# A change to a kernel

A Trainium2 kernel in Tile. Each change is traced through the code before it is run; then its result is given, and at the end why.

## The inputs

From the reference program:

~~~python
D_MODEL = 1024
BATCH = 1
SEQ = 256
DEPTH = 2
N_MIXERS = 2
N_NSA_LAYERS = (DEPTH + N_MIXERS - 1) // N_MIXERS
N_SSD_LAYERS = DEPTH // N_MIXERS
NSA_HEADS = 16
NSA_HEAD_DIM = 64
NSA_KV_GROUPS = 4
NSA_HEADS_PER_GROUP = NSA_HEADS // NSA_KV_GROUPS
COMP_BLOCK = 32
COMP_STRIDE = 16
COMP_HIDDEN = 256
SEL_BLOCK = 64
N_SELECT = 16
N_LOCAL_BLOCKS = 2
WINDOW = 512
N_BRANCHES = 3
WIN_Q_BLOCK = 128
SEL_Q_BLOCK = 16
NSA_Q_DIM = NSA_HEADS * NSA_HEAD_DIM
NSA_KV_DIM = NSA_KV_GROUPS * NSA_HEAD_DIM
NSA_PROJ_DIM = NSA_Q_DIM + 2 * N_BRANCHES * NSA_KV_DIM + NSA_HEADS * N_BRANCHES
SSD_EXPAND = 2
SSD_D_INNER = SSD_EXPAND * D_MODEL
SSD_HEAD_DIM = 64
SSD_HEADS = SSD_D_INNER // SSD_HEAD_DIM
SSD_GROUPS = 4
SSD_STATE = 128
SSD_CONV = 4
SSD_CHUNK = 128
SSD_CONV_DIM = SSD_D_INNER + 2 * SSD_GROUPS * SSD_STATE
SSD_PROJ_DIM = SSD_D_INNER + SSD_CONV_DIM + SSD_HEADS
FFN_HIDDEN = 2816
FFN_CONV = 3
RMS_EPS = 1e-6
NEG_INF = -1e30
SEL_FORCE = 1e9
DEPTH_2 = 1
CHUNK = 64
def setup_inputs(seed=0):
    out = dict(first_inputs(seed))
    for name, value in second_inputs(seed + 1).items():
        if name != "x":
            out[name + "_2"] = value
    return out
def setup_inputs(seed=0):
    import zlib
    import numpy as np
    out = dict(_drawn_inputs(seed))
    spreads = {}
    factors = {'ssd_conv_b': 2.93,
     'ssd_d': 3.053,
     'mem_norm_2': 35.19,
     'norm_pre_mix_2': 3.568,
     'norm_post_mix_2': 6.568,
     'norm_pre_ffn_2': 14.532,
     'norm_post_ffn_2': 91.483,
     'gdn_out_norm_2': 75.183}
    for name, (base, spread) in spreads.items():
        noise = np.random.default_rng([zlib.crc32(name.encode()), seed]).standard_normal(out[name].shape)
        drawn = base * np.exp(spread * noise) if base else spread * noise
        out[name] = __import__('jax').numpy.asarray(drawn.astype(out[name].dtype))
    for name, factor in factors.items():
        out[name] = (out[name] * factor).astype(out[name].dtype)
    return out
~~~

## The kernel

This version passes the check below. Parts that the changes do not touch are left out, as marked.

~~~python
from collections import deque
from contextlib import ExitStack, contextmanager
import numpy as np
import concourse.bass as bass
import concourse.bacc as bacc
import concourse.tile as tile
from concourse import mybir
F32 = mybir.dt.float32
F32R = mybir.dt.float32r
BF16 = mybir.dt.bfloat16
AF = mybir.ActivationFunctionType
ALU = mybir.AluOpType
AX = mybir.AxisListType
PSUM = bass.MemoryType.PSUM
P = 128
S = 256
D = 1024
KT = D // P
FFN = 2816
NPAIR = FFN // P
# ... lines 21 to 26 stand in the diff
STAGES = ("nsa", "ffn0", "ssd", "ffn1", "gdn", "ffn2")
# ... lines 28 to 33 stand in the diff
BF = (1.7, 1.8, 2.5, 0.0, 1.5, 1.2, 1.5, 1.3, 1.2, 1.5, 2.5, 1.5, 1.5, 2.5, 1.5, 1.5, 1.5, 1.5)
GF = (5.0, 5.3, 2.2, 0.0, 1.3, 0.0, 3.8, 0.0, 0.0, 5.2, 5.7, 2.6, 1.3, 0.0, 0.6, 0.0, 0.0, 0.8, 0.0, 2.5, 0.0, 0.0, 5.3, 0.9, 2.0, 0.3, 0.0, 9.0, 15.1, 28.2, 3.0, 6.1, 0.0, 0.0, 1.3, 0.2, 2.3, 0.9, 1.8, 0.0, 0.5, 0.9, 0.0, 1.3, 0.7, 1.3, 0.0, 0.0, 0.0, 4.0, 2.1, 1.2, 1.3, 0.0, 1.0, 0.0, 0.3, 1.2, 0.0, 0.0, 2.1, 9.5, 0.0, 19.3)
W_POOL = ()
W_AHEAD = 62
TAP = 9
TAPG = 0
LEAD_N = 108
# ... lines 41 to 49 left out
POOL_E = 1
# ... lines 51 to 57 left out
    cols, at = [], 0
# ... lines 59 to 70 left out
    same = (i[:, None] // 64 == i[None, :] // 64).astype(np.float32)
# ... lines 72 to 97 left out
PARAM_COLS = {}
DBG = None
def _pack_params(inp):
    cols, at = [], 0
# ... lines 102 to 113 left out
    def rows(v):
# ... lines 115 to 197 left out
class X:
    def __init__(self):
        self.hi, self.lo = [], []
        self.r = self.rb = self.tail = None
class Net:
# ... lines 203 to 206 left out
        self.cp = pool("cp", 1)
        self.wp = pool("wp", W_BUFS)
        self.xp = pool("xp", 1)
        self.np_ = pool("np", 2)
# ... lines 211 to 216 left out
        self.hold = ()
        self.rest = False
        self.pool_lo = 0
        self.lead = 0
        self.before_pool = None
        self.last = self.squared = ()
        self.stage = 0
        self.paces = deque()
    def tail(self, what, n):
        full = [self.cp.tile([P, KT * 48], dt, tag=f"tail{i}", name=self.nm("tail")) for i, dt in enumerate((F32, F32R, F32R))]
        raw, hi, lo = [v[:, :KT * n].rearrange("p (k n) -> p k n", k=KT) for v in full]
        self.nc.sync.dma_start(full[0][:, :KT * n], self.ap[what])
        return raw, hi, lo, full[0]
    def nm(self, s):
        self.n += 1
        return f"{s}_{self.n}"
    def bank(self, kind="b"):
        if kind == "acc":
            return self.pa.tile([P, 512], F32, tag="acc", name=self.nm("acc"))
        return self.pb.tile([P, 512], F32, tag=kind, name=self.nm(kind))
# ... lines 237 to 239 left out
    def pc(self, name, i=0, n=1):
        o, first = PARAM_COLS[name] + i, PARAM_COLS["rest"]
        return self.par0[:, o:o + n] if o < first else self.par[:, o - first:o - first + n]
    def mm(self, out, lhsT, rhs, start=True, stop=True):
        n = 1
        for v in rhs.shape[1:]:
            n *= v
        m = 1
        for v in lhsT.shape[1:]:
            m *= v
        one = max(m, n) / 2400 + 0.002 if lhsT.dtype != F32 else 2 * max(m * 2, n * 2) / 2400 + 0.004
        self.pe += one
        self.nc.tensor.matmul(out, lhsT, rhs, start=start, stop=stop, skip_group_check=True)
    def tr(self, out, in_):
        self.pe += 0.107
        n = in_.shape[0]
        self.nc.tensor.transpose(out, in_, self.c("ident", n)[:, :n])
    def add(self, label, gen):
        self.q.append((label, gen))
    def fill(self, us):
        goal = self.pe + us
        while self.q and self.pe < goal:
            self._step()
# ... lines 263 to 274 left out
        before, self.lead = self.lead, lead
# ... lines 276 to 278 left out
    def run(self, gen):
        for _ in gen:
            pass
# ... lines 282 to 288 left out
    def split(self, src, hi, lo, lo_engine=None):
        self.nc.scalar.activation(hi, src, AF.Copy)
        return (lo_engine or self.nc.vector).tensor_sub(lo, src, hi.bitcast(F32))
    def raw(self, name, s):
        raw = self.wp.tile([P, SLAB], F32, tag="raw", name=self.nm("raw"), bufs=RAW_BUFS)
        self.nc.sync.dma_start(raw, self.ap[name][s])
        return raw
    def slab(self, name, s):
        raw = self.raw(name, s)
        return [self.halves(raw[:, c * 1024:c * 1024 + 1024]) for c in range(2)]
    def first_slabs(self, name, tail, src):
        nc = self.nc
        raws = [self.wp.tile([P, SLAB], F32, tag="raw", name=self.nm("raw"), bufs=RAW_BUFS) for _ in range(2)]
        ws = [[self.pair() for _ in range(2)] for _ in range(2)]
        nc.sync.dma_start(self.par0, self.ap["params"][:, :self.par0.shape[1]])
        for k in range(0, KT, 2):
# ... lines 305 to 308 left out
            if k == 0 and tail is not None:
                tail = self.tail(*tail)
# ... lines 311 to 318 left out
        return [self.wp.tile([P, 1024], F32R, tag=f"w{e}", name=self.nm(f"w{e}")) for e in ("hi", "lo")]
    def halves(self, raw):
        hi, lo = self.pair()
        self.nlo += 1
        with self.after(*self.hold) as st:
            st.enter_context(self.tc.high_priority(offset=W_AHEAD))
            pool = self.pool_lo and self.nlo % self.pool_lo == 0
            if pool and self.before_pool is not None:
                st.enter_context(self.tc.issue_after(self.before_pool.ins))
            self.split(raw, hi, lo, self.nc.gpsimd if pool else None)
        return hi, lo
    def wk(self, w, k, cs):
        return [t.rearrange("p (k c) -> p k c", k=4)[:, k % 4, cs] for t in w[k // 4]]
    def mm3(self, ps, whi, wlo, xhi, xlo, start, stop):
        self.mm(ps, whi, xhi, start, False)
        self.mm(ps, whi, xlo, False, False)
        self.mm(ps, wlo, xhi, False, stop)
    def up(self, name, s, x, evac, tok=False):
        w = self.slab(name, s)
        ps = self.bank("u")
        for c in range(2):
            cs = slice(c * P, c * P + P)
# ... lines 341 to 349 left out
    def down(self, w, accs, y, first, last, tts=(0, 1)):
        for tt in tts:
            ts = slice(tt * P, tt * P + P)
            for half in range(2):
                cs = slice(512 * half, 512 * half + 512)
                self.mm3(accs[2 * tt + half], y[0][:, ts], y[1][:, ts], w[0][:, cs], w[1][:, cs], first, last)
                yield 2 * tt + half
    def stat(self, ps, sq, first, last, ones=None):
        for tt in range(2):
            self.mm(ps[:, tt:tt + 1], sq[:, tt * P:tt * P + P], self.ones_d if ones is None else ones,
                    first and tt == 0, last and tt == 1)
    def rpow(self, ps, gain=1.0, eps=EPS, pool=None):
        nc = self.nc
        pool = pool or self.np_
        ms = pool.tile([P, 2], F32, tag="ms", name=self.nm("ms"))
        self.mean = nc.vector.tensor_scalar(ms, ps[:, :2], eps, None, op0=ALU.add)
        r = pool.tile([P, 2], F32, tag="rs", name=self.nm("rs"), bufs=3)
        self.before_pool = nc.gpsimd.tensor_tensor(r, ms, self.mhalf.to_broadcast([P, 2]), op=ALU.pow)
        if gain != 1.0:
            nc.vector.tensor_scalar(r, r, gain, None, op0=ALU.mult)
        return r
    def warm(self, n):
        ps = self.bank("u") if n else None
        for _ in range(n):
            self.mm(ps[:, :P], self.ones, self.ones)
    def rbank(self, r):
        pr = self.bank()
        for tt in range(2):
            self.mm(pr[:, tt * P:tt * P + P], r[:, tt:tt + 1].to_broadcast([P, P]), self.c("ident"))
        return pr
    @contextmanager
    def after(self, *instructions):
        with ExitStack() as st:
            for ins in instructions:
                st.enter_context(self.tc.issue_after(ins.ins))
            yield st
    @contextmanager
    def urgent(self):
        E = mybir.EngineType
        with self.tc.manual_schedule(engines={E.Activation, E.DVE, E.Pool}), self.tc.high_priority(offset=URGENT):
            yield
    def gains(self, pool, tag="gains"):
        self.gain_row = pool.tile([P, D], F32, tag=tag, name=self.nm("gains"))
# ... lines 393 to 404 stand in the diff
                            junk = self.np_.tile([P, 512], F32, tag="psq", name=self.nm("psq"), bufs=2)
                            self.squared = nc.scalar.activation(junk, accs[half], AF.Square, scale=1 / 32, accum_out=ss[:, half:half + 1])
            one = slice(tt, tt + 1)
            with self.urgent():
                t1 = []
                for half in range(2):
                    t1.append(self.np_.tile([P, 512], F32, tag="t1", name=self.nm("t1"), bufs=4))
                    nc.vector.tensor_tensor(t1[half], accs[2 * tt + half], self.gain_row[:, 512 * half:512 * half + 512], op=ALU.mult)
                nc.vector.scalar_tensor_tensor(ms[:, one], ss[:, 2 * tt:2 * tt + 1], EPS, ss[:, 2 * tt + 1:2 * tt + 2], op0=ALU.add, op1=ALU.add)
                nc.gpsimd.tensor_tensor(r[:, one], ms[:, one], self.mhalf, op=ALU.pow)
# ... lines 415 to 475 stand in the diff
            return nc.scalar.activation(h, src[k // 2][:, k % 2], AF.Copy, scale=self.pc(gain, k))
        def second(k):
            l = self.xp.tile([P, S], F32R, tag=f"xlo{k}", name=self.nm("xlo"))
            x.lo.append(l)
            dve = nc.vector.scalar_tensor_tensor(l, src[k // 2][:, k % 2], self.pc(gain, k), x.hi[k].bitcast(F32), op0=ALU.mult, op1=ALU.subtract)
            sq = self.np_.tile([P, S], F32, tag="sq" if k else "sqs", name=self.nm("sq"), bufs=3 if k else 1)
            nc.scalar.activation(sq, src[k // 2][:, k % 2], AF.Square)
            sqs.append(sq)
            if k:
                pool = nc.gpsimd.tensor_add(sqs[0], sqs[0], sq)
                if k == KT - 1:
# ... lines 487 to 501 stand in the diff
            for k in range(KT):
                self.mm3(ps[:n, :S], tail[1][:, k], tail[2][:, k], x.hi[k], x.lo[k], k == 0, k == KT - 1)
                yield
            flat = tail[3][:n, :S]
            nc.scalar.activation(flat, ps[:n, :S], AF.Copy)
            yield
            x.tail = ps[:, S:]
            for tt in range(2):
                self.tr(x.tail[:, 64 * tt:64 * tt + n], flat[:, tt * P:tt * P + P])
        rest = tails()
        with self.urgent():
            for k in range(KT if left is None else 0):
                first(k)
                if k % 2 == 0:
                    prepare(k)
                self.hold = second(k),
# ... lines 518 to 543 stand in the diff
            then(x)
        self.fill(BF[3 * self.stage])
        if left is None:
            self.stat(st, sqs[0], True, True)
# ... lines 548 to 566 stand in the diff
        return p
    def conv(self, u, p, w, i, taps, bias=None, pool=None):
        nc = self.nc
        col = lambda t: self.pc(w, i * taps + t)
        if bias is None:
            nc.scalar.activation(u, p, AF.Copy, scale=col(taps - 1))
        else:
            nc.scalar.activation(u, p, AF.Identity, scale=col(taps - 1), bias=self.pc(bias, i))
        if pool is not None:
            nc.scalar.activation(pool, p, AF.Copy, scale=col(taps - 2))
            nc.gpsimd.tensor_add(u[:, 1:], u[:, 1:], pool[:, :S - 1])
        for sh in range(1 if pool is None else 2, taps):
            nc.vector.scalar_tensor_tensor(u[:, sh:], p[:, :S - sh], col(taps - 1 - sh), u[:, sh:], op0=ALU.mult, op1=ALU.add)
    def silu2(self, out, u, th):
        self.nc.scalar.activation(th, u, AF.Tanh, scale=0.5)
        self.nc.vector.scalar_tensor_tensor(out, th, 1.0, u, op0=ALU.add, op1=ALU.mult)
    def softplus(self, pool, x, n, shape):
        nc = self.nc
        t = lambda s: pool.tile([P, n], F32, tag=f"sp{s}", name=self.nm("sp" + s), bufs=1)
        ab, e, z, w, p, o = t("ab"), t("e"), t("z"), t("w"), t("p"), t("o")
        nc.vector.scalar_tensor_tensor(ab, x, -1.0, x, op0=ALU.mult, op1=ALU.max)
        nc.scalar.activation(e, ab, AF.Exp, scale=-1.0)
# ... lines 589 to 618 left out
        self.mhalf = mk("mhalf", 1, -0.5)
# ... lines 620 to 633 left out
    def ffn(self, i, conv, left, gain_pre, mem=None):
        nc = self.nc
        with self.tc.tile_pool(name=f"ffn{i}", bufs=3) as fp:
            t = lambda s, dt=F32, b=2: fp.tile([P, S], dt, tag=s, name=self.nm(s), bufs=b)
            ys = {}
            def act(j):
                def evac(ps, x):
                    p = self.scaled(fp, ps, x.rb)
                    if conv:
                        uv, ug = t("uv"), t("ug")
                        self.conv(ug, p[:, 1], f"fcw{i}", NPAIR + j, 3, f"fcb{i}")
                        self.conv(uv, p[:, 0], f"fcw{i}", j, 3, f"fcb{i}")
                    else:
                        uv, ug = p[:, 0], p[:, 1]
                    sg, y, yhi, ylo = t("sg"), t("y"), t("yhi", F32R, 6), t("ylo", F32R, 6)
                    last = nc.scalar.activation(sg, ug, AF.Silu)
                    nc.vector.tensor_mul(y, uv, sg)
                    self.last = last, self.split(y, yhi, ylo)
# ... lines 652 to 665 stand in the diff
            for j in range(3, NPAIR):
                if j == POOL_TO:
                    self.pool_lo = 0
                    self.gains(fp)
                    if mem is not None:
                        prepare = self.mem_kv(fp, mem, i == 1)
                if j >= POOL_TO and mem is not None:
                    next(prepare, None)
# ... lines 674 to 682 stand in the diff
        mm = self.mm
        with self.tc.tile_pool(name="nsa", bufs=1) as ap:
            t = lambda s, shape, dt=F32, b=1: ap.tile(shape, dt, tag=s, name=self.nm(s), bufs=b)
            w2 = t("w2", [P, 2, 2, 64])
            F = [t(f"F{v}", [P, 16, 4, 16]) for v in range(2)]
            for v in range(2):
                nc.gpsimd.memset(F[v][:, :, :, 15:], 0.0)
            kt = [t(f"kt{gp}", [P, 2, S]) for gp in range(2)]
            vt = [t(f"vt{tt}", [P, 2, S]) for tt in range(2)]
            qT = [t(f"q{i}", [P, S]) for i in range(8)]
            def blocks(v):
                def evac(ps, x):
                    p = self.scaled(ap, ps, x.rb, "fp", 1)
                    for g in range(4):
                        e = slice(64 * (g % 2), 64 * (g % 2) + 64)
                        q = p[e, g // 2, :].rearrange("p (n m r) -> p r m n", n=16, m=8)
                        for r in range(2):
                            pos = self.pc(f"cpos{v}{r}", 0, 16)
                            for half in range(2):
                                hs = slice(8 * half, 8 * half + 8)
                                nc.vector.tensor_tensor(F[v][64 * r:64 * r + 64, hs, g, :15], q[:, r, :, half:half + 15],
                                                        pos[e, hs, None].to_broadcast([64, 8, 15]), op=ALU.add)
                return evac
            def keys(b):
                def evac(ps, x):
                    for gp in range(2):
                        nc.vector.tensor_tensor(kt[gp][:, b, :], ps[:, gp * S:gp * S + S], x.rb, op=ALU.mult)
                return evac
            def values(b):
                def evac(ps, x):
                    for tt in range(2):
                        nc.scalar.activation(vt[tt][:, b, :], ps[:, tt * S:tt * S + S], AF.Copy, scale=x.r[:, tt:tt + 1])
# ... lines 715 to 722 left out
            x = self.enter(left, hx, "gain00", "nsa_up", [blocks(0), blocks(1)], ("nsa_gate", 48),
                           then=lambda x: self.add("k0", up(2, x, keys(0))))
# ... lines 725 to 805 left out
            def scores(gp, qt, hh, e):
# ... lines 807 to 817 left out
                for b in range(2):
                    nc.scalar.activation(p[:, b, :], s3[:, b, :], AF.Exp, scale=r8[:, qt:qt + 1], bias=mx[:, b:b + 1],
                                         accum_out=den[:, b:b + 1])
# ... lines 821 to 825 left out
            def gather(gp, qt):
# ... lines 827 to 830 left out
                def weigh():
                    pts, v, first, last = todo.pop(0)
# ... lines 833 to 835 left out
                for e in range(2):
                    pt = self.bank()
                    for hh in range(4):
                        self.tr(pt[:15, hh * P:hh * P + P], pcs[gp][:, qt, hh * 2 + e, :15])
                    pct = t("pct", [16, 512], b=2)
                    nc.scalar.activation(pct[:15], pt[:15], AF.Copy)
                    pts.append(pct[:15])
                    yield
                todo.append((pts, lambda e: vc[:15, 2 * gp + e, :], True, False))
                for b in range(2):
                    for kk in range(qt + 1):
                        pts = []
                        for e in range(2):
                            pt = self.bank()
                            for hh in range(4):
                                self.tr(pt[:, hh * P:hh * P + P], prs[gp, qt, hh, e][:, b, kk * P:kk * P + P])
# ... lines 852 to 854 left out
                            else:
                                nc.scalar.activation(pb, pt, AF.Copy)
                            pts.append(pb)
                            yield
                        weigh()
                        todo.append((pts, lambda e, b=b, kk=kk: vt[kk][:, b, (2 * gp + e) * 64:(2 * gp + e) * 64 + 64], False,
                                     b == 1 and kk == qt))
                        yield
                yield
                weigh()
                po3 = po.rearrange("p (h q) -> p h q", h=4)
                qs = slice(qt * P, qt * P + P)
                ohi, olo = os[gp]
                nc.scalar.activation(ohi[:, :, qs], po3, AF.Copy)
# ... lines 869 to 881 stand in the diff
            self.add("q3", up(9, x, queries(3)))
            each(0, 0)
            self.add("g00", gather(0, 0))
            each(0, 1)
            self.need("q3")
            compressed(1)
            self.add("g01", gather(0, 1))
            each(1, 0)
            self.add("g10", gather(1, 0))
            each(1, 1)
            self.drain()
            out = project(0)
            for _ in range(NSA_OUT):
# ... lines 895 to 903 stand in the diff
        with self.tc.tile_pool(name="ssd", bufs=1) as sp:
            t = lambda s, shape, dt=F32, b=1: sp.tile(shape, dt, tag=s, name=self.nm(s), bufs=b)
            out = {}
            def convsilu(key, i, b=1):
                def evac(ps, x):
                    p = self.scaled(sp, ps, x.rb)
                    u, o = t("u", [P, 2, S], b=2), t(key if b == 1 else key[0], [P, 2, S], b=b)
                    for c in range(2):
                        self.conv(u[:, c], p[:, c], "scw", i + c, 4, "scb", self.np_.tile([P, S], F32, tag="sq", name=self.nm("tap"), bufs=3) if c < TAP else None)
# ... lines 913 to 915 left out
            def gate(key):
                def evac(ps, x):
                    u, o = self.scaled(sp, ps, x.rb), t("z", [P, 2, S], b=4)
# ... lines 919 to 921 left out
            up = lambda s, x, e: self.up("ssd_up", s, x, e)
            xs = lambda g, s, x: up(4 + 2 * g + s, x, convsilu(f"x{g}{s}", 4 * g + 2 * s, 4))
            zs = lambda g, s, x: up(12 + 2 * g + s, x, gate(f"z{g}{s}"))
            x = self.enter(left, None, "gain10", "ssd_up", [convsilu("B0", 16), convsilu("C0", 20)], ("ssd_dt", 32),
                           then=lambda x: (setattr(self, "pool_lo", POOL_E), self.add("z00", zs(0, 0, x))))
            self.pool_lo = POOL_P
            with self.tc.high_priority(offset=URGENT // 2):
                xd = t("xd", [P, 64])
                for tt in range(2):
                    nc.vector.scalar_tensor_tensor(xd[:, 32 * tt:32 * tt + 32], x.tail[:, 64 * tt:64 * tt + 32], x.r[:, tt:tt + 1],
                                                   self.pc("sdtb", 0, 32), op0=ALU.mult, op1=ALU.add)
                dt = self.softplus(sp, xd, 64, None)
                ea, da, dth = t("ea", [P, 32]), t("da", [P, 64]), t("dth", [P, 2, 32])
                nc.scalar.activation(ea, self.pc("salog", 0, 32), AF.Exp)
# ... lines 936 to 939 left out
                nc.vector.tensor_scalar(dsk, self.pc("sd", 0, 16), 0.5, None, op0=ALU.mult)
            self.need("z00")
            self.run(xs(0, 0, x))
            self.add("x01", xs(0, 1, x))
            self.fill(SD)
            ps = self.bank()
            for c in range(2):
                mm(ps[:, 32 * c:32 * c + 32], self.c("tri"), da[:, 32 * c:32 * c + 32])
            mm(ps[:, 64:96], self.ones, da[:, :32])
            acs, boff = t("acs", [P, 96]), t("boff", [P, 32])
            nacs = t("nacs", [P, 32])
            with self.tc.high_priority(offset=URGENT // 2):
                nc.scalar.activation(acs, ps[:, :96], AF.Copy)
                nc.vector.tensor_sub(boff, acs[:, 64:], acs[:, :32])
                nc.vector.tensor_scalar(nacs, acs[:, :32], -1.0, None, op0=ALU.mult)
            self.fill(1.5)
            ps = self.bank()
            for c in range(2):
                self.tr(ps[:32, c * P:c * P + P], acs[:, 32 * c:32 * c + 32])
            ah = t("ah", [64, S], F32R)
            nc.scalar.activation(ah[:32], ps[:32, :S], AF.Copy)
            nc.vector.tensor_sub(ah[32:64], ps[:32, :S], ah.bitcast(F32)[:32])
            def products(g):
                B, C = out[f"B{g // 2}"][:, g % 2], out[f"C{g // 2}"][:, g % 2]
                ps = self.bank()
                mm(ps[:, :S], B[:, :P], C)
                mm(ps[:, S:384], B[:, P:], C[:, P:])
                cbg = t("cb", [P, 3 * P], b=2)
                nc.scalar.activation(cbg[:, :S], ps[:, :S], AF.Copy, scale=0.25)
# ... lines 969 to 982 stand in the diff
                for e in range(2):
                    h = 8 * g + 2 * i + e
                    mm(pr[:, e * S:e * S + S], self.sel32[:, h:h + 1].to_broadcast([64, P]), ah, e == 0, False)
                mm(pr.rearrange("p (e c l) -> p e c l", e=2, c=2)[:, :, 0], self.c16[:, P:2 * P],
                   self.c16[:, None, :P].to_broadcast([P, 2, P]), False, True)
                dd = t("dd", [P, 2, P], b=2)
                heads = [(e, 8 * g + 2 * i + e, e * S) for e in range(2)]
                for e, h, o in heads:
                    nc.vector.tensor_scalar(dd[:, e], pr[:, o + P:o + S], acs[:, 32 + h:33 + h], 0.0, op0=ALU.subtract, op1=ALU.min)
# ... lines 992 to 998 left out
            def mix(g, i, w, xdt):
                py = self.bank()
                for c in range(2):
                    for e in range(2):
                        mm(py[64 * e:64 * e + 64, c * P:S], xdt[:, c, 2 * i + e, :], w[:, e, c * S:c * S + S - c * P],
# ... lines 1004 to 1007 left out
            def gated(g, s):
# ... lines 1009 to 1011 left out
                nc.scalar.activation(sq, o, AF.Square)
                sqs[g, s] = sq
            def normed(g):
# ... lines 1015 to 1021 left out
                rb = t("rg", [P, S], b=2)
# ... lines 1023 to 1031 left out
            for g in range(4):
# ... lines 1033 to 1044 left out
                with self.tc.high_priority(offset=W_FIRST):
                    ws = [weights(g, 0)]
                if g == 0:
                    self.need("x01")
                self.fill(SQ[g])
                for c in range(2):
                    ps = self.bank()
                    for i in range(4):
                        self.tr(ps[:, i * P:i * P + P], out[f"x{g}{i // 2}"][:, i % 2, c * P:c * P + P])
                    nc.vector.tensor_tensor(xdt[:, c], ps.rearrange("p (h d) -> p h d", h=8),
                                            dth[:, c, 8 * g:8 * g + 8, None].to_broadcast([P, 8, 64]), op=ALU.mult)
                if g:
# ... lines 1057 to 1059 left out
                    self.add(f"o{g - 1}", project(g - 1))
                for i in range(5):
                    if 0 < i < 4:
                        with self.tc.high_priority(offset=W_FIRST):
                            ws.append(weights(g, i))
                    if i:
                        mix(g, i - 1, ws[i - 1], xdt)
# ... lines 1067 to 1069 left out
                            gated(g, i - 3)
                    if i < 4:
                        self.fill(SP[4 * g + i])
                if g < 3:
                    self.need(f"x{g + 1}1")
                else:
                    self.fill(SE)
# ... lines 1077 to 1085 stand in the diff
        x = X()
        mt = t("memT", [P, KT, S])
        nc.sync.dma_start(mt, self.ap["memT"].rearrange("p (k s) -> p k s", k=KT))
        tot = t("msum", [P, S])
        def prepare():
            for k in range(KT):
                h, l = t(f"mhi{k}", [P, S], F32R), t(f"mlo{k}", [P, S], F32R)
                g = self.pc("mem_norm_2", k)
                with self.after(*self.last):
                    nc.scalar.activation(h, mt[:, k], AF.Copy, scale=g)
                    nc.vector.scalar_tensor_tensor(l, mt[:, k], g, h.bitcast(F32), op0=ALU.mult, op1=ALU.subtract)
                    sq = tot if k == 0 else t("msq", [P, S], b=2)
                    nc.scalar.activation(sq, mt[:, k], AF.Square)
                    if k:
                        nc.gpsimd.tensor_add(tot, tot, sq)
                x.hi.append(h)
                x.lo.append(l)
                yield
            ps = self.bank()
            self.stat(ps, tot, True, True)
            x.r = self.rpow(ps, pool=mp)
            yield
            pr = self.rbank(x.r)
            x.rb = t("mrb", [P, S])
            nc.scalar.activation(x.rb, pr[:, :S], AF.Copy)
# ... lines 1111 to 1127 left out
    def gdn(self, left):
        nc = self.nc
        self.paces = deque(GF)
        mm = self.mm
        with self.tc.tile_pool(name="gdn", bufs=1) as gp:
# ... lines 1133 to 1145 left out
            x = self.enter(left, None, "norm_pre_mix_2", "gdn_up", [conv2(two(kn, 0), 8), conv2(two(kn, 1), 10)], ("gdn_ab", 16),
                           then=lambda x: (setattr(self, "pool_lo", POOL_E), self.add("k2", up(2, x, conv2(two(kn, 2), 12)))))
# ... lines 1148 to 1157 left out
            def attention():
                ps_, pts_, yy = {}, {}, [None]
                def scores(h):
# ... lines 1161 to 1168 left out
                    for tt in range(2):
                        nc.scalar.activation(p[:, tt], p3[:, tt], AF.Exp, scale=rsc[:, tt:tt + 1], bias=mx[:, tt:tt + 1],
                                             accum_out=den[:, tt:tt + 1])
# ... lines 1172 to 1175 left out
                def turn(h):
                    pt = self.bank()
                    for k in range(2):
                        for tt in range(2):
                            self.tr(pt[:, k * S + tt * P:k * S + tt * P + P], ps_[h][:, tt, k * P:k * P + P])
                    pts_[h] = t("u", [P, 512], b=2)
                    nc.scalar.activation(pts_[h], pt, AF.Copy)
# ... lines 1183 to 1241 left out
            cs = lambda tt, c: slice(tt * P + 64 * c, tt * P + 64 * c + 64)
# ... lines 1243 to 1245 left out
            half = lambda a, tt: a[:, 8 * tt:8 * tt + 8]
            def each(f, kind="acc"):
                pss = [self.bank(kind) for _ in range(2)]
# ... lines 1249 to 1266 left out
            def rows(ps, n):
# ... lines 1268 to 1281 left out
            def sums(a, n, ones, add, gain):
# ... lines 1283 to 1289 left out
                ms, r = t("l2m", [P, 16], b=2), t("l2r", [P, 16], b=2)
# ... lines 1291 to 1296 left out
            def scale(a, rh):
# ... lines 1298 to 1309 left out
            xp, yt = t("xp", [P, 16, 32]), t("yt", [P, 16, 32])
# ... lines 1311 to 1436 left out
            def scan(hg):
# ... lines 1438 to 1442 left out
                for n in range(4):
                    tt, c = n // 2, n % 2
                    old, new = sts[:, (n + 1) % 2], sts[:, n % 2]
# ... lines 1446 to 1470 left out
            def norm(hg):
# ... lines 1472 to 1476 left out
                for i in range(0, 4, 2):
# ... lines 1478 to 1481 left out
                    rb = t("u", [P, 2, S], b=2)
                    nc.scalar.activation(rb, ps.rearrange("p (c s) -> p c s", c=2), AF.Copy)
                    for c in range(2):
                        h = H[i + c]
                        y = spare("sq", 3)
                        nc.vector.scalar_tensor_tensor(y, o[:, i + c], self.pc("gon"), rb[:, c], op0=ALU.mult, op1=ALU.mult)
# ... lines 1488 to 1493 left out
            accs = []
            order = [8, 9, 10, 11, 0, 1, 2, 3, 4, 5, 6, 7]
            def prepared(k):
                if k % 2 == 0:
                    wd[0] = self.slab("gdn_out", k // 2)
                hi = self.xp.tile([P, S], F32R, tag=f"xhi{k % KT}", name=self.nm("yhi"))
                lo = self.xp.tile([P, S], F32R, tag=f"xlo{k % KT}", name=self.nm("ylo"))
                self.split(ymem[k - 8] if k >= 8 else zs[0][:, k], hi, lo)
                return wd[0][k % 2], (hi, lo)
            def project(ks):
                for k in ks:
                    w, y = prepared(k)
                    if not accs:
                        accs.extend(self.bank("acc") for _ in range(4))
                    yield from self.down(w, accs, y, k == 8, False)
            wd = [None]
# ... lines 1510 to 1518 stand in the diff
        net = Net(tc, ctx, ap, out)
        net.start()
        net.stage = STAGES.index(stages[0])
        left = None
        if "nsa" in stages:
            with net.ahead(LEAD_N):
                left = net.nsa(left)
        with tc.tile_pool(name="kv0", bufs=1) as kv0:
            if "ffn0" in stages:
                left = net.ffn(0, True, left, "gain02", kv0)
            if "ssd" in stages:
                with net.ahead(LEAD_S):
                    left = net.ssd(left)
            with tc.tile_pool(name="kv1", bufs=1) as kv1:
                if "ffn1" in stages:
                    left = net.ffn(1, True, left, "gain12", kv1)
                if "gdn" in stages:
                    net.start_rest()
                    for i, kv in enumerate((kv0, kv1)):
                        if f"ffn{i}" not in stages:
                            with tc.tile_pool(name="mem", bufs=1) as mp:
                                net.run(net.mem_kv(mp, kv, i == 1))
                                net.drain()
                    with net.ahead(LEAD_G):
                        left = net.gdn(left)
        if "ffn2" in stages:
            net.ffn(2, False, left, "norm_pre_ffn_2")
def make(arrays, stages=STAGES):
    nc = bacc.Bacc("TRN2", target_bir_lowering=False, num_devices=1)
    ap = {k: nc.dram_tensor(f"in_{k}_dram", a.shape, mybir.dt.from_np(a.dtype), kind="ExternalInput").ap()
          for k, a in arrays.items()}
    out = nc.dram_tensor("out_0_dram", (P, 2 * D), F32, kind="ExternalOutput").ap()
# ... lines 1551 to 1561 left out
~~~

## The check

Each version is built for the chip and then run in the instruction-level simulator with its race detector on. The run must end, and the outputs must be finite and agree with the reference within bounds. A version can fail by a data race, a semaphore race, a deadlock, NaN or inf, wrong values, a read of memory that it has not written, or a refusal by the build. The simulator fills memory that was never written with NaN and refuses most reads of bytes that still belong to an earlier tile. Tile gives a tile its slot at its first write; tiles of one tag take their slots in the order in which the code first writes them, while other ready work may be reordered; a deadlock over slots is found when the kernel is built.

## Change 1, to the kernel above

~~~diff
--- before.py
+++ after.py
@@ -21,6 +21,7 @@
 EPS = 1e-6
 SLAB = 2048
 LAG = 4
+LAST = 3
 WARM = (4, 8, 16)
 RAW_BUFS = 3
 W_BUFS = 5
@@ -28,6 +29,7 @@
 URGENT = 2000
 HOLD = 4
 TAIL_IN = 1
+NEXT = (("gain02", "ffn_up0"), ("gain10", "ssd_up"), ("gain12", "ffn_up1"), ("norm_pre_mix_2", "gdn_up"), ("norm_pre_ffn_2", "ffn_up2"))
 NSA_OUT = 2
 NF = (1.8, 4.3, 1.0, 1.7, 0.0, 25.4, 27.1, 36.4, 3.6, 0.6, 0.0, 1.7, 0.6, 0.0, 5.9, 0.0, 17.5, 0.6, 1.4, 1.6, 2.0, 0.0, 0.3, 0.9, 22.3, 0.7, 3.9, 10.1, 17.8, 8.3, 2.0, 7.7, 15.3)
 ATT = 1
@@ -393,12 +395,46 @@
         self.nc.sync.dma_start(self.gain_row, self.ap["post_gains"][self.stage])
     def leave(self, items, accs):
         nc = self.nc
+        more = self.stage < len(STAGES) - 1
         left = X()
         left.r = self.np_.tile([P, 2], F32, tag="xr", name=self.nm("xr"))
         ss, sh, ms, r = [self.np_.tile([P, n], F32, tag=f"post{i}", name=self.nm("post")) for i, n in enumerate((4, 2, 4, 2))]
+        if more:
+            gain, name = NEXT[self.stage]
+            raws = [self.raw(name, i) for i in range(2)]
+            left.ws = [[], []]
+            self.hold = ()
+            self.pool_lo = 0
+        left.quarter = lambda c, i: left.ws[i].append(self.halves(raws[i][:, c * 1024:c * 1024 + 1024]))
+        turned = {}
+        def turn(half, tt):
+            turned[half, tt] = self.bank()
+            for k in range(4):
+                self.tr(turned[half, tt][:, k * P:k * P + P], self.h[tt][:, (4 * half + k) * P:(4 * half + k) * P + P])
+        def feature(k, tt):
+            if tt == 0:
+                for v, e in ((left.hi, "hi"), (left.lo, "lo")):
+                    v.append(self.xp.tile([P, S], F32R, tag=f"x{e}{k}", name=self.nm(f"x{e}")))
+            ts = slice(tt * P, tt * P + P)
+            h, l = left.hi[k][:, ts], left.lo[k][:, ts]
+            ps = turned[k // 4, tt][:, k % 4 * P:k % 4 * P + P]
+            act = nc.scalar.activation(h, ps, AF.Copy, scale=self.pc(gain, k))
+            return act, nc.vector.scalar_tensor_tensor(l, ps, self.pc(gain, k), h.bitcast(F32), op0=ALU.mult, op1=ALU.subtract)
+        def stat(tt):
+            one = slice(tt, tt + 1)
+            junk = self.np_.tile([P, D], BF16, tag="psq", name=self.nm("psq"), bufs=2)
+            nc.scalar.activation(junk, self.h[tt], AF.Square, scale=1 / 32, accum_out=sh[:, one])
+            nc.vector.tensor_scalar(ms[:, 2 + tt:3 + tt], sh[:, one], EPS, None, op0=ALU.add)
+            self.before_pool = nc.gpsimd.tensor_tensor(left.r[:, one], ms[:, 2 + tt:3 + tt], self.mhalf, op=ALU.pow)
+        left.turn, left.feature, left.stat = turn, feature, stat
+        if more:
+            left.quarter(0, 0)
+            left.quarter(0, 1)
         for tt in range(2):
             for n, (w, y) in enumerate(items):
                 last = n == len(items) - 1
+                if last and tt and more:
+                    turn(0, 0)
                 for half in self.down(w, accs, y, False, last, (tt,)):
                     if last:
                         with self.urgent():
@@ -415,61 +451,34 @@
                 for half in range(2):
                     h = self.h[tt][:, 512 * half:512 * half + 512]
                     self.added = nc.vector.scalar_tensor_tensor(h, t1[half], r[:, one], h, op0=ALU.mult, op1=ALU.add)
-                    if self.stage == len(STAGES) - 1:
+                    if not more:
                         nc.sync.dma_start(self.out[:, D * tt + 512 * half:D * tt + 512 * half + 512], h)
-            def stat(one=one, tt=tt):
-                junk = self.np_.tile([P, D], BF16, tag="psq", name=self.nm("psq"), bufs=2)
-                nc.scalar.activation(junk, self.h[tt], AF.Square, scale=1 / 32, accum_out=sh[:, one])
-                nc.vector.tensor_scalar(ms[:, 2 + tt:3 + tt], sh[:, one], EPS, None, op0=ALU.add)
-                self.before_pool = nc.gpsimd.tensor_tensor(left.r[:, one], ms[:, 2 + tt:3 + tt], self.mhalf, op=ALU.pow)
-            if tt == 0:
-                early = stat
-        if self.stage < len(STAGES) - 1:
-            with self.urgent():
-                early()
-        left.stat = stat
-        if self.stage < len(STAGES) - 1:
+            if more and tt == 0:
+                left.quarter(1, 0)
+                left.quarter(1, 1)
+        if more:
+            turn(1, 0)
             self.fill(BF[3 * self.stage + 2])
-        self.covered = len(self.q) > 0
         self.drain()
         self.stage += 1
         return left
-    def enter(self, left, src, gain, name, evacs, tail=None, tok=(False, False), then=None):
+    def enter(self, left, src, gain, name, evacs, tail=None, then=None):
         nc = self.nc
-        x = X()
+        x = X() if left is None else left
         self.nlo = 0
         if left is None:
             ws, prepare, tail = self.first_slabs(name, tail, src)
             self.start_rest()
             self.warm(WARM[2])
         else:
+            ws = left.ws
             if tail is not None:
                 tail = self.tail(*tail)
                 self.split(*tail[:3])
-            raws = [self.raw(name, s) for s in range(2)]
-            ws = [[], []]
-            self.hold = ()
-            self.pool_lo = 0
-            quarter = lambda c, s: ws[s].append(self.halves(raws[s][:, c * 1024:c * 1024 + 1024]))
-            for c, s in ((0, 0), (0, 1), (1, 0)):
-                quarter(c, s)
         pss = [self.bank("acc") for _ in range(2)]
         if left is None:
             st = self.bank()
         sqs = []
-        turned = {}
-        def turn(k, tt):
-            if k // 2 not in turned:
-                turned[k // 2] = self.bank()
-            o = k % 2 * S + tt * P
-            self.tr(turned[k // 2][:, o:o + P], self.h[tt][:, k * P:k * P + P])
-        def feature(k):
-            h, l = [self.xp.tile([P, S], F32R, tag=f"x{e}{k}", name=self.nm(f"x{e}")) for e in ("hi", "lo")]
-            x.hi.append(h)
-            x.lo.append(l)
-            ps = turned[k // 2][:, k % 2 * S:k % 2 * S + S]
-            act = nc.scalar.activation(h, ps, AF.Copy, scale=self.pc(gain, k))
-            return act, nc.vector.scalar_tensor_tensor(l, ps, self.pc(gain, k), h.bitcast(F32), op0=ALU.mult, op1=ALU.subtract)
         def first(k):
             h = self.xp.tile([P, S], F32R, tag=f"xhi{k}", name=self.nm("xhi"))
             x.hi.append(h)
@@ -487,15 +496,28 @@
                     self.hold += (pool,)
             return dve
         def products(k):
-            for w, ps, tk in zip(ws, pss, tok):
+            for w, ps in zip(ws, pss):
                 for c in range(2):
                     cs = slice(c * P, c * P + P)
-                    out = ps[:, c * S:c * S + S]
-                    first, last = k == 0 and c == 0, k == KT - 1 and c == 1
-                    if tk:
-                        self.mm3(out, x.hi[k][:, cs], x.lo[k][:, cs], *self.wk(w, k, slice(0, S)), first, last)
-                    else:
-                        self.mm3(out, *self.wk(w, k, cs), x.hi[k], x.lo[k], first, last)
+                    self.mm3(ps[:, c * S:c * S + S], *self.wk(w, k, cs), x.hi[k], x.lo[k], k == 0 and c == 0, k == KT - 1 and c == 1)
+        def by_token(k, tt):
+            ts = slice(tt * P, tt * P + P)
+            hi, lo = x.hi[k][:, ts], x.lo[k][:, ts]
+            outs = [ps[:, tt * S:tt * S + S] for ps in pss]
+            whs = [self.wk(w, k, slice(0, S)) for w in ws]
+            f, l = k == 0 and tt == 0, k == KT - 1 and tt == 1
+            for out, wh in zip(outs, whs):
+                self.mm(out, hi, wh[0], f, False)
+            for out, wh in zip(outs, whs):
+                self.mm(out, lo, wh[0], False, False)
+            for out, wh in zip(outs, whs):
+                self.mm(out, hi, wh[1], False, l)
+        rows = []
+        def away(tt):
+            for i, ps in enumerate(pss):
+                if tt == 0:
+                    rows.append(self.np_.tile([P, 512], F32, tag="t1", name=self.nm("rows"), bufs=4))
+                nc.scalar.activation(rows[i][:, tt * S:tt * S + S], ps[:, tt * S:tt * S + S], AF.Copy, scale=x.r[:, tt:tt + 1])
         def tails():
             ps = self.bank("acc")
             n = tail[1].shape[2]
@@ -518,26 +540,20 @@
                 products(k)
                 if TAIL_IN and tail is not None:
                     next(rest)
-        if left is not None:
-            for k in range(4):
-                turn(k, 0)
-            if not self.covered:
-                self.warm(WARM[1])
-            for k in range(4):
-                turn(k, 1)
         with self.urgent():
-            for k in range(0 if left is None else KT):
-                new = feature(k)
-                if k == 1:
-                    quarter(1, 1)
-                if k == 3:
-                    left.stat()
-                products(k)
-                if k in (1, 3):
-                    for j in range(4):
-                        turn(k + 3 + j % 2, j // 2)
-                if k == HOLD:
-                    self.hold = new
+            for tt in range(0 if left is None else 2):
+                for k in range(KT):
+                    new = left.feature(k, tt)
+                    by_token(k, tt)
+                    if tt == 0 and k in (4, 6):
+                        left.turn(k // 2 - 2, 1)
+                    if tt == 1 and k == HOLD:
+                        self.hold = new
+                    if k == (7, 5)[tt]:
+                        left.stat(0) if tt == 0 else away(0)
+                if tt:
+                    left.stat(1)
+                    away(1)
         if tail is not None:
             self.add("tail", rest)
         if then is not None:
@@ -548,19 +564,28 @@
             with self.urgent():
                 x.r = self.rpow(st)
         else:
-            x.r = left.r
+            turned = X()
+            for i, e in enumerate(evacs):
+                ps = self.bank("acc")
+                for c in range(2):
+                    for tt in range(2):
+                        self.tr(ps[:, c * S + tt * P:c * S + tt * P + P], rows[i][:, tt * S + c * P:tt * S + c * P + P])
+                e(ps, turned)
         self.fill(BF[3 * self.stage + 1])
         pr = self.rbank(x.r)
         x.rb = self.np_.tile([P, S], F32, tag="rb", name=self.nm("rb"))
         with self.urgent():
             nc.scalar.activation(x.rb, pr[:, :S], AF.Copy)
         self.hold = ()
-        for e, ps in zip(evacs, pss):
-            e(ps, x)
+        if left is None:
+            for e, ps in zip(evacs, pss):
+                e(ps, x)
         if tail is not None:
             self.need("tail")
         return x
     def scaled(self, pool, ps, rb, tag="p", bufs=2):
+        if rb is None:
+            return ps.rearrange("p (c s) -> p c s", c=2)
         p = pool.tile([P, 2, S], F32, tag=tag, name=self.nm(tag), bufs=bufs)
         with self.tc.high_priority(offset=URGENT // 2):
             self.nc.vector.tensor_tensor(p, ps.rearrange("p (c s) -> p c s", c=2), rb[:, None, :].to_broadcast([P, 2, S]), op=ALU.mult)
@@ -652,14 +677,16 @@
                     ys[j] = (yhi, ylo)
                 return evac
             up = lambda j, x: self.up(f"ffn_up{i}", j, x, act(j))
-            wd, accs = [None], []
+            wd, accs, items = [None], [], []
             def down(j):
                 if j == 0:
                     accs.extend(self.bank("acc") for _ in range(4))
                 if j % 2 == 0:
                     wd[0] = self.slab(f"ffn_down{i}", j // 2)
-                if j < NPAIR - 2:
+                if j < NPAIR - LAST:
                     self.run(self.down(wd[0][j % 2], accs, ys.pop(j), j == 0, False))
+                else:
+                    items.append((wd[0][j % 2], ys.pop(j)))
             x = self.enter(left, None, gain_pre, f"ffn_up{i}", [act(0), act(1)], then=lambda x: self.add("up2", up(2, x)))
             self.pool_lo = POOL_LO
             self.need("up2")
@@ -674,9 +701,9 @@
                 self.run(up(j, x))
                 if j >= LAG:
                     down(j - LAG)
-            for j in range(NPAIR - LAG, NPAIR - 1):
+            for j in range(NPAIR - LAG, NPAIR):
                 down(j)
-            return self.leave([(wd[0][j % 2], ys.pop(j)) for j in (NPAIR - 2, NPAIR - 1)], accs)
+            return self.leave(items, accs)
     def nsa(self, left):
         nc = self.nc
         self.paces = deque(NF)
@@ -869,13 +896,17 @@
                 nc.vector.tensor_sub(olo[:, :, qs], po3, ohi.bitcast(F32)[:, :, qs])
             accs = []
             y = lambda gp, k: (os[gp][0][:, k, :], os[gp][1][:, k, :])
-            def project(gp, n=2):
+            items = []
+            def project(gp):
                 if not accs:
                     accs.extend(self.bank("acc") for _ in range(4))
-                for s in range(n):
-                    w = self.slab("nsa_out", gp * 2 + s)
-                    for kk in range(2):
-                        yield from self.down(w[kk], accs, y(gp, 2 * s + kk), gp + s + kk == 0, False)
+                for k in range(4):
+                    if k % 2 == 0:
+                        w = self.slab("nsa_out", gp * 2 + k // 2)
+                    if 4 * gp + k < KT - LAST:
+                        yield from self.down(w[k % 2], accs, y(gp, k), gp + k == 0, False)
+                    else:
+                        items.append((w[k % 2], y(gp, k)))
             each = lambda gp, qt: [(scores(gp, qt, hh, e), self.pace()) for hh in range(4) for e in range(2)]
             compressed(0)
             self.gains(ap, "F0")
@@ -895,9 +926,8 @@
                 next(out)
             self.add("g11", between(gather(1, 1), out, 1))
             self.drain()
-            self.run(project(1, 1))
-            w = self.slab("nsa_out", 3)
-            return self.leave([(w[kk], y(1, 2 + kk)) for kk in range(2)], accs)
+            self.run(project(1))
+            return self.leave(items, accs)
     def ssd(self, left):
         nc = self.nc
         mm = self.mm
@@ -969,14 +999,17 @@
                 nc.vector.scalar_tensor_tensor(cbg[:, S:], ps[:, S:384], 0.25, self.c("tri"), op0=ALU.mult, op1=ALU.mult)
                 return cbg
             cb = {}
-            accs, ys = [], {}
-            def project(g, n=2):
+            accs, ys, items = [], {}, []
+            def project(g):
                 if not accs:
                     accs.extend(self.bank("acc") for _ in range(4))
-                for s in range(n):
-                    w = self.slab("ssd_out", 2 * g + s)
-                    for kk in range(2):
-                        yield from self.down(w[kk], accs, ys[g][2 * s + kk], g + s + kk == 0, False)
+                for k in range(4):
+                    if k % 2 == 0:
+                        w = self.slab("ssd_out", 2 * g + k // 2)
+                    if 4 * g + k < 2 * KT - LAST:
+                        yield from self.down(w[k % 2], accs, ys[g][k], g + k == 0, False)
+                    else:
+                        items.append((w[k % 2], ys[g][k]))
             def weights(g, i):
                 ee = t("ee", [P, 2, 3 * P], b=2)
                 pr = self.bank()
@@ -1077,9 +1110,8 @@
                     normed(g)
                     self.drain()
             self.pool_lo = 0
-            self.run(project(3, 1))
-            w = self.slab("ssd_out", 7)
-            return self.leave([(w[kk], ys[3][2 + kk]) for kk in range(2)], accs)
+            self.run(project(3))
+            return self.leave(items, accs)
     def mem_kv(self, mp, kv, tokens):
         nc = self.nc
         t = lambda s, shape, dt=F32, b=1: mp.tile(shape, dt, tag=s, name=self.nm(s), bufs=b)
@@ -1510,9 +1542,9 @@
             self.add("out", project(order[:8]))
             norm(1)
             self.drain()
-            self.run(project(order[8:-2]))
+            self.run(project(order[8:-LAST]))
             self.pool_lo = 0
-            return self.leave([prepared(k) for k in order[-2:]], accs)
+            return self.leave([prepared(k) for k in order[-LAST:]], accs)
 def build(tc, ap, out, stages):
     with ExitStack() as ctx:
         ctx.enter_context(tc.manual_schedule(engines={mybir.EngineType.PE}))
~~~

### Trace

1. Hunks in order.
 - Constants: `LAST = 3` and `NEXT`, five (gain, weight) pairs.
 - `leave`: two `raw` tiles, four `halves` calls (tags `whi`, `wlo`), `turn` (PSUM tag `b`), `feature` (tags `xhi`/`xlo`), `stat`, and early `turn(0, 0)` and `turn(1, 0)`. `covered` goes.
 - `enter`: `x` becomes `left`, and the slabs come from `left.ws`.
 - `enter` products: `by_token` into the two `acc` banks; `away` copies to `rows` (tag `t1`).
 - `enter` end: transposes of `rows` into new `acc` banks, evacs called with an empty `X()`; `scaled` passes PSUM through.
 - `ffn`, `nsa`, `ssd`, `gdn`: the last three products go to `leave` instead of two.

2. `NEXT` indices. Stage 0 (nsa) gives `("gain02", "ffn_up0")`, stage 1 `("gain10", "ssd_up")`, stage 4 `("norm_pre_ffn_2", "ffn_up2")`. Stage 5 has `more` false, so `gain` and `raws` are never touched there. The names match the `self.enter` calls. Closed.

3. Are the held products complete? ffn: `NPAIR` = 22, `j < 19` runs and 19, 20, 21 are appended. The loop to 21 calls `down(0..17)`, then `range(18, 22)` does the rest. nsa: `4 * gp + k < 5`, so item k = 1, 2, 3 of gp 1. ssd: limit 13, again k = 1, 2, 3 of g 3. gdn: `order[-3:]` = 5, 6, 7; `prepared(5)` uses `wd[0][1]` from the slab made at k = 4, and 6 makes a new slab. Start flags remain on the first product. Closed.

4. `by_token` arithmetic. lhsT is `x.hi[k][:, ts]` [128,128] and rhs is `wh` [128,256], so `ps[:, tt*256:...]` holds tokens by features. Start is only at k = 0, tt = 0. PSUM page of the Trainium skill: `first_mm` clears the bits of the whole 2 KiB bank. Then tt = 1's k = 0 finds clear bits in columns 256..511 and overwrites, and later trips add. No second start exists in that bank. The three products hi·hi, lo·hi, hi·lo are those of `mm3`. Closed.

5. `away(0)` at tt = 1, k = 5 reads columns 0..255 while later matmuls write 256..511 of the same bank. That would be a collision if unordered; Tile serialises same-bank accesses of two engines. `x.r[:, 0:1]` is written by `left.stat(0)` at tt = 0, k = 7; `stat(1)` stands before `away(1)`. Closed.

6. Transposing back: source `rows[i][:, tt*256 + c*128 ...]`, destination `ps[:, c*256 + tt*128 ...]`, the feature-by-token layout that `scaled` expects. Scaling already happened per token. With `rb` None, `act` reads PSUM: `conv` has one PSUM tensor input `p` beside SBUF `u`, and Pool only adds SBUF tiles. In ffn2 `tensor_mul(y, uv, sg)` has one PSUM input. Legal. The body of gdn's `conv2` is left out and nothing is claimed on it.

7. Operands of `turn` and `feature`. `self.h[tt]` [P,128] is transposed into an fp32 bank, and `feature` reads 128 columns from `turned[k // 4, tt]` at `k % 4 * P`. k = 0 reads 0..127, k = 7 reads 384..511 of `turned[1, tt]`. `turn(0, 0)` stands after tt = 0's `self.added` writes `h`. `turn(0,1)` and `turn(1,1)` come at k = 4 and 6, before the tt = 1 features. `turn(1,1)` may wait for the bank of `turned[1,0]`, whose last reader `feature(7, 0)` is on ACT/DVE and needs nothing from PE after it. Closed.

8. Slots of `whi`/`wlo`: `W_BUFS = 5`. At ffn's `leave`, pairs 19, 20, 21 are live. `quarter(0,0)` and `quarter(0,1)` make five. `quarter(1,0)` and `quarter(1,1)`, coded after the tt = 0 trip, take the slots of 19 and 20 once PE has run items 0 and 1 of tt = 1. Those matmuls do not need the quarters, so there is no cycle here. After item 2, pair 21's slot is free: four slots held, one free.

9. What runs between then and the users of the quarters? `turn(1, 0)`, `self.fill(BF[...])`, `self.drain()`. Is the queue empty there? nsa, ssd and gdn drain before `leave`, apart from directly run projections, so it is empty for them. In ffn0 and ffn1 `prepare = self.mem_kv(...)` is stepped once per j up to 21. It spends eight yields on the k loop and one after `rpow`. At most a few steps remain, too few for projections at one step each, and no fill or drain stands in the ffn loop. `net.run(net.mem_kv(...))` followed by `net.drain()` elsewhere shows that `mem_kv` leaves work in the queue, and the removed `self.covered = len(self.q) > 0` distinguished exactly this case. So the memory projections are run by the fill and drain inside ffn's `leave`.

10. What does such a queued projection take? The common form, `up`, begins `w = self.slab(name, s)`, and `slab` calls `halves` twice: two pairs. Live pairs: q(0,0), q(0,1), q(1,0), q(1,1) plus two = 6 against 5. The first takes the free slot; the second must wait for a quarter to be released. q(0,0) is released after `by_token(3, 1)` in the next `enter`. PE is under `manual_schedule`, and the memory matmuls are coded before `by_token`. They need the second pair; the second pair needs `by_token`; `by_token` stands behind them on PE. That is a cycle. In the old code the quarters were made after `drain`, so the pairs were free.

11. The same span on PSUM tag `b`: `turned[0,0]` and `turned[1,0]` are held across the drain until the features in `enter`. The count of `b` banks is left out, so that is only a second possible cycle. The `raw` tag: two held of three slots, released after their halves; no cycle.

12. Remaining: `rows` (tag `t1`, 4 bufs) needs two slots, and leave's four `t1` tiles are finished by then. `acc` in `enter`: two `pss`, one tail, and two for transposes after `pss` is released, with PE earlier than them; at least four exist because `accs` takes four. Closed.

13. Weighing: arithmetic and operand rules hold. The one fault is that four quarters of the next stage's weights stay held across the queue drained in ffn0's `leave`, where a slab needs two pairs and one slot remains. The body that adds the queued work is left out, so its use of `slab` is inferred from `up` and from the queue evidence. If so, the build finds a slot deadlock before any value is computed. Forecast: deadlock.

Verdict before the run: it deadlocks (chance of passing: 27 in 100).

### Result

The version deadlocked.

~~~text
DeadlockException: Deadlock detected!
Tile tail_1737_9408 (needed by I-9411, InstDMACopy from kernel.py::230) is waiting for a slot of tag 'tail0' of pool 'cp' (bufs=1); all of that tag's slots are held by tail_821_4415.
Tile whi_812_4297 (needed by I-4299, InstActivation from kernel.py::292) is waiting for a slot of tag 'whi' of pool 'wp' (bufs=5); all of that tag's slots are held by whi_791_4187, whi_793_4191, whi_799_4234, whi_801_4238, whi_810_4293.
Tile raw_881_4774 (needed by I-4775, InstDMACopy from kernel.py::296) is waiting for a slot of tag 'raw' of pool 'wp' (bufs=3); all of that tag's slots are held by raw_809_4291, raw_815_4351, raw_859_4667.
If the tiles on a line above must be live at the same time, raise bufs= for their tag or give some of them another tag.
  line 1590, in kernel: nc = make(arrays)
  line 1583, in make: with tile.TileContext(nc) as tc:
~~~

## Trying a fix

Step 10 found this cycle. By name order, the holders `whi_791`, `whi_793`, `whi_799` and `whi_801` are the four quarters; `whi_810` and the waiting `whi_812` are the halves of queued slab `raw_809`. The `tail0` and `raw` lines likely follow from the blocked PE.

~~~diff
--- before.py
+++ after.py
@@ -454,11 +454,11 @@
                     if not more:
                         nc.sync.dma_start(self.out[:, D * tt + 512 * half:D * tt + 512 * half + 512], h)
-            if more and tt == 0:
-                left.quarter(1, 0)
-                left.quarter(1, 1)
         if more:
             turn(1, 0)
             self.fill(BF[3 * self.stage + 2])
         self.drain()
+        if more:
+            left.quarter(1, 0)
+            left.quarter(1, 1)
         self.stage += 1
         return left
~~~

Only two quarters now span the drain, so a queued slab's two pairs make four of five. The later quarters wait only for PE work coded before them. Two of three `raw` slots stay held longer, leaving one that recycles. The remaining risks are the two `b` banks held across the drain, whose count is left out, and the unprinted body of `conv2`, now handed PSUM. The names suggest one bank per queued slab, likely tag `u`. Chance of passing: 77 in 100.

The patched version passed the check.

The run confirms that two quarters across the drain leave room for the queued slabs. It also settles the forecast's two risks, the `b` banks and `conv2`, which rested on left-out lines, though only for the check; it was not run on a chip. The patch cures the fault. It gives up the earlier place in the code of `quarter(1, 0)` and `quarter(1, 1)` in every stage but the last, which makes no quarters, and does so also where the queue is empty.

## Why change 1 failed

The deciding rule comes from the message and the code: a tile waits while all slots of its tag are held, and a quarter's slot returns only after PE, in its manual order, has run the `by_token` matmuls that read it. Before the change, `enter` made the quarters after the `drain` in `leave`, when no queued slab remained.

On a chip. The build stops while the instructions are being ordered, so no program exists and nothing reaches a chip.

The trace in hindsight. The forecast of a deadlock was right, and step 10 decided it. Step 9 rested on left-out lines, the rest of `mem_kv` and `POOL_TO`. The result supports it: two slabs, `raw_809` and `raw_815`, were made before `tail_821`. Step 11's doubt about tag `b` is not in the message. The patched version still holds `turned[0, 0]` and `turned[1, 0]` across `drain` and passes, so that is no fault there. The `raw` wait in the message does not refute step 11, since those tiles likely pile up behind the `whi` cycle.

To carry over. When weight tiles are prefetched earlier, across a drain of queued work on the same tag, count held tiles plus those the queued work needs against `bufs`. Then check whether the releasing matmul stands behind the queued ones in PE's fixed order.
